# A change to a kernel

A Trainium2 kernel in raw Bass. Each change is traced through the code before it is run; then its result is given, and at the end why.

## The inputs

From the reference program:

~~~python
D_MODEL = 1024
BATCH = 1
SEQ = 256
DEPTH = 2
N_A_LAYERS = DEPTH // 2
N_B_LAYERS = DEPTH - N_A_LAYERS
RMS_EPS = 1e-6
RET_HEADS = 4
RET_QK_DIM = D_MODEL // RET_HEADS
RET_V_DIM = 2 * D_MODEL // RET_HEADS
RET_CHUNK = 128
RET_IN = 2 * RET_HEADS * RET_QK_DIM + 2 * RET_HEADS * RET_V_DIM
FFN_HIDDEN = ((8 * D_MODEL + 3 * 256 - 1) // (3 * 256)) * 256
NSA_HEADS = 16
NSA_GROUPS = 4
NSA_REP = NSA_HEADS // NSA_GROUPS
NSA_HEAD_DIM = 64
CMP_LEN = 32
CMP_STRIDE = 16
CMP_HIDDEN = 256
SEL_LEN = 64
SEL_TOPK = 16
WINDOW = 512
Q_BLOCK = 128
NSA_IN = NSA_HEADS * NSA_HEAD_DIM + 3 * NSA_HEADS
KV_SHARED_OUT = 6 * NSA_GROUPS * NSA_HEAD_DIM
REL_BUCKETS = 32
REL_MAX_DIST = 128
DEPTH_2 = 1
CTX_LEN = 256
GRID_W = 64
EPS = 1e-6
CHUNK = 128
A_GROUPS = 8
A_WIDTH = 1024
A_GROUP_DIM = A_WIDTH // A_GROUPS
N_HEADS = 16
N_KV_HEADS = 4
HEAD_DIM = 64
B_WIDTH = N_HEADS * HEAD_DIM
KV_WIDTH = N_KV_HEADS * HEAD_DIM
WINDOW_2 = 128
BLOCK = 128
ROPE_BASE = 10000.0
OFF_U = 0
def setup_inputs(seed=0):
    out = dict(first_inputs(seed))
    for name, value in second_inputs(seed + 1).items():
        if name != "x":
            out[name + "_2"] = value
    return out
def setup_inputs(seed=0):
    import zlib
    import numpy as np
    out = dict(_drawn_inputs(seed))
    spreads = {}
    factors = {'ctx_2': 8.0,
     'c_ctx_2': 8.0,
     'b_ada_2': 8.0,
     'norm1_g_2': 8.0,
     'b_merge_gate_2': 8.0,
     'gmlp_ln_g_2': 8.0,
     'gmlp_ln_b_2': 8.0,
     'b_spatial_2': 8.0,
     'attn_sink_2': 8.0,
     'w_proj_b_2': 5.398,
     'norm2_g_2': 8.0,
     'w_router_2': 3.566,
     'w_exp_gate_2': 3.777,
     'w_exp_up_2': 3.515,
     'w_exp_down_2': 3.51}
    for name, (base, spread) in spreads.items():
        noise = np.random.default_rng([zlib.crc32(name.encode()), seed]).standard_normal(out[name].shape)
        drawn = base * np.exp(spread * noise) if base else spread * noise
        out[name] = __import__('jax').numpy.asarray(drawn.astype(out[name].dtype))
    for name, factor in factors.items():
        out[name] = (out[name] * factor).astype(out[name].dtype)
    return out
~~~

## The kernel

This version passes the check below. Parts that the changes do not touch are left out, as marked.

~~~python
from contextlib import ExitStack
import numpy as np
import concourse.bass as bass
from concourse import mybir
F32 = mybir.dt.float32
F32R = mybir.dt.float32r
ALU = mybir.AluOpType
ACT = mybir.ActivationFunctionType
AX_X = mybir.AxisListType.X
P = 128
D = 1024
T = 256
DC = D // P
# ... lines 14 to 17 left out
HID = ((8 * D + 3 * 256 - 1) // (3 * 256)) * 256
PAIRS = HID // 256
# ... lines 20 to 62 left out
U_KV = U_F0 + 3 * PAIRS
U_W1 = U_KV + 6
U_NQ = U_W1 + 4
U_MIX = U_NQ + 4
ADA_UNITS = [U_MIX + i for i in (0, 1, 2, 3, 6, 7, 8, 9)]
NO_UNITS = [U_MIX + i for i in (4, 5, 10, 11)]
U_F1 = U_MIX + 12
U_IN2 = U_F1 + 3 * PAIRS
# ... lines 71 to 118 left out
def program(nc, a, out):
    ctx = ExitStack()
    with ctx:
# ... lines 122 to 169 left out
        ps = ctx.enter_context(nc.psum_tensor("ps", [P, 8, 512], F32))
# ... lines 171 to 207 left out
        o_n = at(24, DC, T)
# ... lines 209 to 337 left out
        f_hidden = sem("f_hidden")
# ... lines 339 to 343 left out
        nq_ev = sem("nq_ev")
# ... lines 345 to 353 left out
        cc_pe = sem("cmp_scores_then_turned")
        cc_dve = sem("cmp_added_less_max_scaled")
        cc_act = sem("cmp_exp_then_pT")
        s_pv = sem("s_pv")
        s_ov = sem("s_ov")
# ... lines 359 to 435 left out
        def _(sp):
# ... lines 437 to 481 left out
            for u in range(3 * PAIRS):
                if u == 3 * PAIRS - 2:
# ... lines 484 to 494 left out
            for half in range(2):
                for k in range(4 * half, 4 * half + 4):
                    load(ADA_UNITS[k], ada_v[:, k, 0:UNIT], 0)
                for u in range(2 * half, 2 * half + 2):
                    load(NO_UNITS[u], row_src(a["nsa_w_out"], u), 2)
            for u in range(5):
                load(U_F1 + u, a["ffn_units1"][u], 0)
            with sp.Fori(0, (PAIRS - 3) // 2) as i:
# ... lines 503 to 546 left out
        def split_hi(act, U, r=0):
            n = SPLIT_NO[U]
            act.wait_ge(landed[U % RING], r * (96 // RING) + 16 * (U // RING + 1))
            if n >= 2:
                taken(act, SPLIT_UNITS[n - 2], r)
            for q in range(2):
                c = slice(q * UNIT // 2, (q + 1) * UNIT // 2)
                act.activation(w_hi[:, n % 2, c], ring[U % RING][:, c], ACT.Copy).then_inc(hi_ready, 1)
        def split_lo(dve, U, r=0):
            n = SPLIT_NO[U]
            for q in range(2):
                c = slice(q * UNIT // 2, (q + 1) * UNIT // 2)
                dve.wait_ge(hi_ready, r * 12 + (2 * n + q + 1))
                dve.tensor_tensor(w_lo[:, n % 2, c], ring[U % RING][:, c], w_hi[:, n % 2, c],
                                  ALU.subtract).then_inc(lo_ready, 1)
# ... lines 562 to 578 left out
        def pair_lo(dve, x0, u, src):
            dve.wait_ge(xhi_ready, x0 + u + 1)
            c = slice(2 * (u % 4), 2 * (u % 4) + 2)
            dve.tensor_tensor(x_lo[:, c, :], src, x_hi[:, c, :], ALU.subtract).then_inc(xlo_ready, 1)
        def two_chunks(v, u):
            return v[:, 2 * u:2 * u + 2, :]
        def split_tokens_hi(act, src, ready):
            for k in range(DC):
                act.wait_ge(xn_ready, ready + k + 1)
                act.activation(x_hi[:, k, :], src[:, k, :], ACT.Copy).then_inc(xhi_ready, 1)
        def token_lo(dve, x0, src, k):
            dve.wait_ge(xhi_ready, x0 + k + 1)
            dve.tensor_tensor(x_lo[:, k, :], src[:, k, :], x_hi[:, k, :], ALU.subtract).then_inc(xlo_ready, 1)
        def acc_chunk(banks, k):
            return ps[:, banks[k // 2], (k % 2) * T:(k % 2) * T + T]
        def w_pT(hd):
            return sq[:, 4 * (hd % 2):4 * (hd % 2) + 4, :]
        def gate_unit(f, j):
            U0 = (U_F0, U_F1)[f]
            return U0 + (2 * j if j < 2 else 3 * j - 1)
        def out_unit(f, j):
            U0 = (U_F0, U_F1)[f]
            return U0 + (3 * j + 4 if j < PAIRS - 1 else 3 * PAIRS - 1)
        def gate_bank(f, j):
            return (0, 4)[f] + 2 * (j % 2)
        def hidden_of(j):
            return f_hid[:, j % 2, :].rearrange("p (c t) -> p c t", c=2)
        def head_parts(hd):
            return slice(64 * (hd % 2), 64 * (hd % 2) + 64), hd // 2, hd // (HEADS // GROUPS)
        def n_parts(S):
# ... lines 609 to 615 stand in the diff
                pe.wait_ge(landed[U % RING], r * (96 // RING) + 16 * (U // RING + 1))
            def warm(n, bank, c0):
                for _ in range(n):
                    pe.matmul(ps[:, bank, c0:c0 + P], ones[:], ones[:], start=True, stop=True)
            def norm(n):
                if n in AFTER_POST:
                    pe.wait_ge(eps_ready, AFTER_POST[n] + 1)
                    pe.matmul(ps[:, SUM_BANK[n], 0:T], ones[:], eps_r2, start=True, stop=False)
                for q in ADDED[n]:
                    if q == 0:
                        pe.wait_ge(sq_added, 2 * n + 2)
                    elif n not in POST_NO:
                        pe.wait_ge(sq_ready, 4 * n + q + 1)
                    for c in (2 * q, 2 * q + 1):
                        if q and n in POST_NO:
                            pe.wait_ge(*((sq_ready, 4 * n + 4) if c == 7 else (sq_half, POST_NO[n] + 1)))
                        mm = pe.matmul(ps[:, SUM_BANK[n], 0:T], ones[:], sq[:, c, :], start=c == 0 and n not in AFTER_POST,
                                       stop=c == 2 * ADDED[n][-1] + 1)
                mm.then_inc(ss_ready, 1)
            def turn_rs(n, i):
                pe.wait_ge(rs_ready, RS_NO[n] + 1)
                for t in range(2):
                    mm = pe.transpose(ps[:, 6, t * P:t * P + P], rs[:, t * P:t * P + P], ident)
                mm.then_inc(rt_tr, 1)
            def col_products(U, bank, place, r=0, x0=None):
                n = SPLIT_NO[U]
                hi, lo = parts_of(U)
                for b in range(2):
                    for k in range(8):
                        if b == 0 and k % 4 == 0:
# ... lines 646 to 710 left out
            def row_pair(U0, u, n, x0, banks, free=None):
                pe.wait_ge(xlo_ready, x0 + u + 1)
                row_T(U0 + u, [two_chunks(v, u % 4) for v in (x_hi, x_lo)], banks, u == 0, u == n - 1,
                      free=free if u == 0 else None)
            def bias_table(half):
                if half == 0:
                    pe.wait_ge(btab_in, BTAB_IN)
                    pe.matmul(ps[0:HEADS, 3, 0:384], rel[0:33, 0:HEADS], bucket_rows, start=True,
                              stop=True).then_inc(brow_mm, 1)
                for i in range(N_CMP // 3):
                    j = half * (N_CMP // 3) + i
                    mm = pe.matmul(ps[:, 2, i * 3 * HEADS:(i + 1) * 3 * HEADS], bucket_cmp[:, j * P:(j + 1) * P], rel[:],
                                   start=True, stop=True)
                mm.then_inc(brow_mm, 1)
            pe.wait_ge(constants_set, 1)
            hi, lo = parts_of(U_RET)
            for k in range(8):
                if k % 4 == 0:
                    pe.wait_ge(lo_ready, k // 4 + 1)
                pe.wait_ge(xlo_ready, k + 1)
                for b in range(2):
                    for i, (w, x) in enumerate(((hi, x_hi), (hi, x_lo), (lo, x_hi))):
                        mm = pe.matmul(ps[:, 5, b * T:b * T + T], w[:, k, b::2], x[:, k, :],
                                       start=k == 0 and i == 0 and b == 0, stop=k == 7 and i == 2,
                                       skip_group_check=True)
            mm.then_inc(used, 1)
            norm(N_PRE0)
            col_products(U_RET + 1, 7, lambda b, w, x: (w[:, b::2], x))
            pe.wait_ge(first_in, FIRST_IN)
            def ada(k):
# ... lines 741 to 747 stand in the diff
                mm.then_inc(used, 1)
            def ada_sum(b):
                pe.wait_ge(rt_ev, b + 1)
                pe.wait_ge(ada_add, 8 * b + 8)
                for j in range(4):
                    mm = pe.matmul(ps[32 * j:32 * j + 32, 6, :], ones[:, 0:32], ada_accs[b][:, 512 * j:512 * j + 512],
                                   start=True, stop=True)
                mm.then_inc(ada_tr, 1)
            def ada_turn(i, bank):
                pe.wait_ge(ada_ev, i + 1)
                for m in range(4):
                    mm = pe.transpose(ps[:, bank, m * P:m * P + P], ada_rows[:, m * P:m * P + P], ident)
                mm.then_inc(ada_tr, 1)
            for u in range(2, 8):
                pe.wait_ge(qk_rot, u - 1)
                col_products(U_RET + u, 5 + 2 * (u % 2), lambda b, w, x: (w[:, b::2], x))
                if u == 2:
                    turn_rs(N_PRE0, 0)
            for u in range(8):
                if u == 2:
                    pe.wait_ge(qk_rot, 8)
                if u >= 4 and u % 2 == 0:
                    pe.wait_ge(v_ev, u - 2)
                wide_tok(U_RET + 8 + u, ((2, 3), (5, 7))[u // 2 % 2], u % 2)
            def g_unit(u):
                pe.wait_ge(*((g_sc, u - 1) if u >= 2 else (v_ev, 7 + u)))
                col_T(U_RET + 16 + u, 5 + 2 * (u % 2))
            def scores(hd):
                pe.wait_ge(qk_done, 2 * hd + 2)
# ... lines 777 to 783 left out
                                   start=c == 0, stop=c == 1)
                mm.then_inc(sc_mm, 1)
            scores(0)
            for hd in range(RET_HEADS):
                g_unit(2 * hd)
                pe.wait_ge(sc_ev, hd + 1)
                pe.wait_ge(v_ev, 8)
                if hd:
                    pe.wait_ge(on_ev, hd)
                for e in range(4):
                    o = ps[:, 2 + e // 2, (e % 2) * T:(e % 2) * T + T]
                    c0 = hd * RET_V + e * P
                    pe.matmul(o, v_r[:, 0, c0:c0 + P], sT[:, hd % 2, 0:T], start=e % 2 == 0, stop=False,
                              skip_group_check=True)
                    mm = pe.matmul(o[:, P:T], v_r[:, 1, c0:c0 + P], sT[:, hd % 2, T:T + P], start=False, stop=True,
                                   skip_group_check=True)
                mm.then_inc(o_mm, 1)
                g_unit(2 * hd + 1)
                if hd == 0:
                    ada_sum(0)
                elif hd == 1:
                    ada_turn(0, 6)
                if hd + 1 < RET_HEADS:
                    scores(hd + 1)
                pe.wait_ge(osq_added, hd + 1)
                for e in range(2):
                    mm = pe.matmul(ps[:, 4, 0:T], ones[:], sq[:, e, :], start=e == 0, stop=e == 1)
                mm.then_inc(oss, 1)
            for u in range(8):
                row_pair(U_RO, u, 8, X_RO, ACC[N_POST0], ((g_sc, 7), None, (g_sc, 8), (oroot, 4)))
            norm(N_POST0)
            pe.wait_ge(on_ev, 4)
            bias_table(0)
            def ffn(f, U0, x0, n):
                base, acc = f * PAIRS, ACC[(N_POSTF0, N_POSTF1)[f]]
                def gu(U, j, r=0):
                    if j >= 2:
                        pe.wait_ge(f_gate, r * 2 + (base + j - 1))
                    col_T(U, gate_bank(f, j), r)
                    if j >= 2:
                        pe.wait_ge(f_hidden, r * 2 + (base + j - 1))
                    col_T(U + 1, gate_bank(f, j) + 1, r)
                def o(U, j, r=0, first=False):
                    pe.wait_ge(flo_ready, r * 2 + (f * (PAIRS - 1) + j + 1))
                    row_T(U, (f_hi, f_lo), acc, first, False, r)
                pair_products(U0, (gate_bank(f, 0), gate_bank(f, 0) + 1), by_feature, x0, n)
                if f == 0:
                    pe.wait_ge(brow_ev, 1)
                    pe.wait_ge(cbias_ev, 1)
                else:
                    pe.wait_ge(ctx_act, 4)
                    pe.wait_ge(lgc_ev, 1)
                gu(U0 + 2, 1)
                pe.wait_ge(root_ready, n + 1)
                o(U0 + 4, 0, first=True)
                with pe.Fori(0, (PAIRS - 3) // 2) as i:
                    for c in range(2):
                        gu(U0 + 5 + 3 * c, 2 + c, i)
                        o(U0 + 7 + 3 * c, 1 + c, i)
                gu(U0 + 29, 10)
                o(U0 + 31, 9)
                pe.wait_ge(xlo_ready, (X_H0, X_H1)[f] + 1)
                row_T(U0 + 32, [two_chunks(v, 0) for v in (x_hi, x_lo)], acc, False, True)
            ffn(0, U_F0, X_F0, N_PREF0)
            norm(N_POSTF0)
            bias_table(1)
            warm(10, 1, 0)
# ... lines 851 to 891 left out
            def n_scores(p):
                if p:
                    pe.wait_ge(s_add, 2 * p)
                if p % 2 == 0:
                    pe.wait_ge(nq_ev, p // 2 + 2)
                heads = [head_parts(2 * p + odd) for odd in range(2)]
                for odd, (pp, ch, g) in enumerate(heads):
                    pe.matmul(ps[:, 2 * odd, :], q_n[pp, ch, P:T], kd[pp, :, g, :], start=True, stop=True)
                for odd, (pp, ch, g) in enumerate(heads):
                    pe.matmul(ps[:, 2 * odd + 1, 0:T], q_n[pp, ch, 0:P], kd[pp, :, g, 0:P], start=True,
                              stop=True).then_inc(s_mm, 1)
            def cmp_scores(b):
                pe.wait_ge(nq_ev, 2 * b + 3)
# ... lines 905 to 921 left out
            pe.wait_ge(nq_ev, 1)
# ... lines 923 to 931 left out
            n_scores(0)
            half_unit(U_NQ + 1, 7, 1)
            n_scores(1)
# ... lines 935 to 943 left out
            def n_turn(hd):
                S = n_s[hd % 4]
                pe.wait_ge(s_p, hd + 1)
                if hd:
                    pe.wait_ge(s_trev, hd)
                for br in range(2):
                    late = S[:, br * T:br * T + T]
                    early = S[:, 512 + br * P:512 + br * P + P]
                    pe.transpose(ps[:, 4 + br, 0:P], early, ident)
                    pe.transpose(ps[:, 4 + br, P:T], late[:, 0:P], ident)
                    mm = pe.transpose(ps[:, 4 + br, T:T + P], late[:, P:T], ident)
                mm.then_inc(s_tr, 1)
            def n_values(p):
                pe.wait_ge(s_trev, 2 * p + 2)
                if p % 4 == 0:
                    pe.wait_ge(cc_act, 2 * (p // 4) + 2)
                if p:
                    pe.wait_ge(s_ov, p)
                outs = []
                for odd in range(2):
                    pp, ch, g = head_parts(2 * p + odd)
                    outs.append((odd, ps[pp, 6, 0:T], slice(g * HD, g * HD + HD), g))
                for br in range(2):
                    for odd, o, d, g in outs:
                        pe.matmul(o, v_n[:, br, 0, d], n_pT[(2 * p + odd) % 4][:, br, 0:T], start=br == 0, stop=False,
                                  skip_group_check=True)
                    for odd, o, d, g in outs:
                        pe.matmul(o[:, P:T], v_n[:, br, 1, d], n_pT[(2 * p + odd) % 4][:, br, T:T + P], start=False, stop=False,
                                  skip_group_check=True)
                rows = slice(32 * (p % 4), 32 * (p % 4) + 32)
                pe.matmul(ps[:, 6, 0:T], vc[rows, p // 4, :], n_pc[rows, p // 4, :], start=False, stop=True,
                          skip_group_check=True).then_inc(s_pv, 2)
            def out_unit(u):
                row_pair(NO_UNITS[u] - u, u, 4, X_NO, ACC[N_POST1])
            pe.wait_ge(nq_ev, 3)
            half_unit(U_NQ + 2, 7, 0)
            pe.wait_ge(c_kvev, 3)
            cmp_scores(0)
            half_unit(U_NQ + 2, 7, 1)
            n_turn(0)
            n_scores(2)
            pe.wait_ge(nq_ev, 4)
            half_unit(U_NQ + 3, 7, 0)
            n_turn(1)
            half_unit(U_NQ + 3, 7, 1)
            cmp_turn(0)
            n_turn(2)
            n_scores(3)
# ... lines 992 to 997 stand in the diff
            n_turn(5)
            n_values(2)
# ... lines 1000 to 1018 stand in the diff
            pe.wait_ge(s_add, HEADS)
            out_unit(0)
            n_turn(14)
            out_unit(1)
            n_turn(15)
            n_values(6)
            ada(4)
            ada(5)
            n_values(7)
            ada(6)
            ada(7)
            out_unit(2)
            ada_turn(2, 7)
            out_unit(3)
            norm(N_POST1)
            pe.wait_ge(ctx_act, 3)
            for c in range(8):
                mm = pe.matmul(ps[:, 6, 0:T], ones[:], ctx_sq[:, c, :], start=c == 0, stop=c == 7)
            mm.then_inc(ctx_mm, 1)
            pe.wait_ge(wr_set, 2)
            pe.matmul(ps[:, 7, 0:EXPERTS], ones[:], wr_sum, start=True, stop=False, skip_group_check=True)
            by_half = gs2.rearrange("p (i m c) -> p c i m", i=2, c=2)
            for b in range(2):
                for half in range(2):
                    pe.matmul(ps[64 * half:64 * half + 64, 7, 16 + 8 * b:24 + 8 * b], ident[:, b::2],
                              by_half[:, half], start=False, stop=True, skip_group_check=True)
            pe.transpose(ps[0:DC, 7, 64:64 + P], mod[:, 0, 40:48], ident).then_inc(brow_mm, 1)
            ffn(1, U_F1, X_F1, N_PREF1)
            norm(N_POSTF1)
            def keys(src, bank):
                for b in range(2):
                    for k in range(8):
                        mm = pe.matmul(ps[:, bank, b * T:b * T + T], slot8(U_K)[:, k, b * P:b * P + P], src[:, k, :],
                                       start=k == 0, stop=k == 7)
                return mm
            def values(src, bank, t, ks):
                for k in ks:
                    mm = pe.matmul(ps[:, bank, t * T:t * T + T], src[:, k, t * P:t * P + P],
                                   slot8(U_V)[:, k, :], start=k == 0, stop=k == 7)
                return mm
            pe.wait_ge(ctx_ready, 2)
            take(U_K)
# ... lines 1061 to 1210 left out
            warm(20, 6, 0)
# ... lines 1212 to 1216 left out
            warm(2, 6, 0)
# ... lines 1218 to 1223 left out
            warm(5, 6, 0)
# ... lines 1225 to 1246 left out
            def expert(e):
# ... lines 1248 to 1290 left out
                for w in range(8, 12):
                    last = e * E_UNITS + w == E_LOADS - 1
                    if last:
                        warm(10, 5, 0)
# ... lines 1295 to 1312 left out
            warm(2, 5, 0)
            moe(EXPERTS)
        @block.scalar
        def _(act):
# ... lines 1317 to 1357 left out
            split_hi(act, U_RET + 1)
# ... lines 1359 to 1366 left out
            for u in range(2, 10):
                split_hi(act, U_RET + u)
            act.wait_ge(rt_ev, 1)
            for u in range(8):
# ... lines 1371 to 1376 left out
                split_hi(act, U_RET + 10 + u)
# ... lines 1378 to 1391 left out
            for hd in range(RET_HEADS - 1):
                g_out(2 * hd)
                split_hi(act, U_RET + 18 + 2 * hd)
                o_squares(hd)
                g_out(2 * hd + 1)
                split_hi(act, U_RET + 19 + 2 * hd)
# ... lines 1398 to 1401 left out
            split_hi(act, U_RO)
# ... lines 1403 to 1409 left out
            split_hi(act, U_RO + 1)
            pair_hi(act, 1, two_chunks(o_r, 1))
            o_root(3)
            for u in range(2, 8):
                split_hi(act, U_RO + u)
# ... lines 1415 to 1418 left out
            def post(n, last, U):
                act.activation(table_of[:], ones[:, 0:1], ACT.Sqrt)
                split_hi(act, U)
# ... lines 1422 to 1443 left out
            def ffn(f, n, between=None):
                base, hbase = f * PAIRS, f * (PAIRS - 1)
# ... lines 1446 to 1448 left out
                def hidden_hi(j, r=0):
                    act.wait_ge(f_hidden, r * 2 + (base + j + 1))
                    if j:
                        taken(act, out_unit(f, j - 1), r)
                    act.activation(f_hi, hidden_of(j), ACT.Copy).then_inc(fhi_ready, 1)
                def silu_and_split(j, r=0):
                    split_hi(act, out_unit(f, j - 1), r)
                    silu(j, r)
                    split_hi(act, gate_unit(f, j + 1), r)
                    split_hi(act, gate_unit(f, j + 1) + 1, r)
                    hidden_hi(j, r)
                split_hi(act, gate_unit(f, 1))
# ... lines 1461 to 1464 left out
                split_hi(act, gate_unit(f, 1) + 1)
# ... lines 1466 to 1470 left out
                with act.Fori(0, (PAIRS - 3) // 2) as i:
                    silu_and_split(2, i)
                    silu_and_split(3, i)
                split_hi(act, out_unit(f, 9))
                silu(10)
                split_hi(act, out_unit(f, 10))
                act.wait_ge(f_hidden, base + 11)
# ... lines 1478 to 1483 left out
            split_hi(act, U_KV + 2)
# ... lines 1485 to 1488 left out
            split_hi(act, U_KV + 3)
            split_hi(act, U_KV + 4)
            for u in (1, 3):
# ... lines 1492 to 1502 left out
                if u == 1:
                    split_hi(act, U_KV + 5)
# ... lines 1505 to 1513 left out
            split_hi(act, U_NQ)
# ... lines 1515 to 1517 left out
            split_hi(act, U_NQ + 1)
# ... lines 1519 to 1522 left out
            act.activation(gates[:, :, 4:6], ps[:, 4, 0:96].rearrange("p (t n r) -> p n t r", t=2, r=3)[:, :, :, 0],
                           ACT.Exp, scale=-1.0).then_inc(nq_ev, 1)
# ... lines 1525 to 1528 left out
            def q_out(u):
                taken(act, U_NQ + u)
                act.activation(q_n[:, 2 * u:2 * u + 2, :],
                               ps[:, 5 if u == 0 else 7, :].rearrange("p (c t) -> p c t", c=2), ACT.Copy,
                               scale=HD ** -0.5).then_inc(nq_ev, 1)
            for u in range(2):
                q_out(u)
                split_hi(act, U_NQ + 2 + u)
            def n_exp(hd):
                S, s = n_s[hd % 4], st[:, hd % 4, :]
                act.wait_ge(s_add, hd + 1)
                for i, part in enumerate([S[:, 0:T], S[:, T:512], S[:, 512:640], S[:, 640:768]]):
                    ins = act.activation(part, part, ACT.Exp, scale=-1.0, bias=s[:, 6 + i:7 + i],
                                         accum_out=s[:, 12 + i:13 + i])
                ins.then_inc(s_exp, 1)
            def n_pout(hd):
                act.wait_ge(s_tr, hd + 1)
                if hd >= 4:
                    act.wait_ge(s_pv, hd - hd % 2 - 2)
                act.activation(n_pT[hd % 4], ps[:, 4:6, 0:384], ACT.Copy).then_inc(s_trev, 1)
            def cmp_exp(b):
                act.wait_ge(cc_dve, 3 * b + 2)
                v = n_c.rearrange("p t h n -> p (t h n)")
                act.activation(v, v, ACT.Exp).then_inc(cc_act, 1)
            def cmp_pout(b):
                act.wait_ge(cc_pe, 2 * b + 2)
                act.activation(n_pc[:, b, :], cmp_place(b), ACT.Copy).then_inc(cc_act, 1)
            def o_hi(u):
                act.wait_ge(s_ov, 2 * u + 2)
                pair_hi(act, u, two_chunks(o_n, u))
            n_exp(0)
            n_exp(1)
            n_exp(2)
            q_out(2)
            n_pout(0)
            n_exp(3)
            cmp_exp(0)
            n_pout(1)
            n_exp(4)
            q_out(3)
            cmp_pout(0)
            n_pout(2)
            n_exp(5)
            n_pout(3)
            split_hi(act, NO_UNITS[0])
            n_exp(6)
            n_pout(4)
            n_exp(7)
            cmp_exp(1)
            n_pout(5)
            split_hi(act, NO_UNITS[1])
            n_exp(8)
            n_pout(6)
            n_pout(7)
            n_exp(9)
            n_exp(10)
            cmp_pout(1)
            n_pout(8)
            n_exp(11)
            n_pout(9)
            n_exp(12)
            n_pout(10)
            o_hi(0)
            n_exp(13)
            n_pout(11)
            o_hi(1)
            n_exp(14)
            n_pout(12)
            n_exp(15)
            n_pout(13)
            n_pout(14)
            o_hi(2)
            n_pout(15)
            act.dma_start(ctxn, a["ctxT"].rearrange("(k p) t -> p k t", p=P)).then_inc(ctx_in, 16)
            split_hi(act, NO_UNITS[2])
            o_hi(3)
            split_hi(act, NO_UNITS[3])
            ada_rows_out(2, 7)
            act.wait_ge(ctx_in, 16)
            for q in range(2):
                ins = act.activation(ctx_sq[:, 4 * q:4 * q + 4, :], ctxn[:, 4 * q:4 * q + 4, :], ACT.Square)
            ins.then_inc(ctx_act, 1)
            post(N_POST1, U_F1 - 1, U_F1)
            tokens_hi(N_POST1, "ffn_pre1")
            def mixer_loads():
                act.dma_start(ln_g, a["gmlp_ln_g_2"].partition_broadcast(P)).then_inc(ln_in, 16)
                act.dma_start(ln_b, a["gmlp_ln_b_2"].partition_broadcast(P)).then_inc(ln_in, 16)
                act.dma_start(bs, a["b_spatial_2"].partition_broadcast(P)).then_inc(ln_in, 16)
                act.dma_start(ws, a["w_spatialT"]).then_inc(ln_in, 16)
            ffn(1, N_PREF1, mixer_loads)
            post(N_POSTF1, U_IN2 - 1, U_IN2)
            squares(N_IN2, of_h, lambda q: (h_ready, POST[N_POSTF1] + 2 * q + 2))
            act.wait_ge(ctx_mm, 2)
            act.activation(kw_raw[:, 1, :], ps[:, 7, :], ACT.Copy).then_inc(kc_ev, 1)
            roots(N_IN2)
            split_tokens_hi(act, xn, XN[N_IN2])
            act.wait_ge(ctx_mm, 3)
            act.activation(vw_tok[:, 2:4, :], ps[:, 6, :].rearrange("p (t n) -> p t n", t=2),
                           ACT.Copy).then_inc(vw_ev, 1)
            for u in range(4):
                taken(act, U_IN2 + u)
                if u % 2:
                    for t in range(2):
                        act.activation(va[:, t, 512 * (u // 2):512 * (u // 2) + 512], ps[:, 2 * (u // 2) + t, :],
                                       ACT.Gelu_apprx_tanh).then_inc(va_ev, 1)
                split_hi(act, U_IN2 + u + 2)
            taken(act, U_K)
            act.activation(kw_raw[:, 0, :], ps[:, 7, :], ACT.Copy).then_inc(qw_ev, 1)
            split_hi(act, U_UA)
# ... lines 1638 to 1643 left out
            split_hi(act, U_UA + 1)
            for u in range(4):
# ... lines 1646 to 1649 left out
                split_hi(act, U_UA + 2 + u)
# ... lines 1651 to 1659 left out
            for u in range(4):
# ... lines 1661 to 1663 left out
                split_hi(act, U_Q + 2 + u)
# ... lines 1665 to 1693 left out
            for hd in range(HEADS):
# ... lines 1695 to 1703 left out
                if hd % 2 == 0 and p < 7:
                    split_hi(act, U_G + 2 + p if p < 6 else U_PA)
            act.wait_ge(s_tr, 2 * HEADS)
            act.activation(w_pT(15)[:, 2:4, :], ps[:, 1, :].rearrange("p (k t) -> p k t", k=2), ACT.Copy).then_inc(s_trev, 1)
            for u in range(4):
                act.wait_ge(ya_done, u + 1)
                pair_hi(act, u, two_chunks(ya, u))
                if u == 0:
                    split_hi(act, U_PA + 1)
            act.wait_ge(s_ov, 16)
            for u in range(4):
                split_hi(act, U_PA + 2 + u)
# ... lines 1716 to 1721 left out
            for u in range(3):
                split_hi(act, U_PB + 2 + u)
            for u in range(4):
                act.wait_ge(merged, u + 1)
                pair_hi(act, u, two_chunks(gb, u))
                if u == 0:
                    split_hi(act, U_WO + 1)
            split_hi(act, U_WO + 2)
            split_hi(act, U_WO + 3)
# ... lines 1731 to 1769 left out
        def _(dve):
# ... lines 1771 to 1940 left out
            def ffn(f, n, between=None):
                base, hbase = f * PAIRS, f * (PAIRS - 1)
# ... lines 1943 to 1952 left out
                def hidden(j, r=0):
                    dve.wait_ge(f_sc, r * 2 + (base + j + 1))
                    taken(dve, gate_unit(f, j) + 1, r)
                    dve.tensor_tensor(f_hid[:, j % 2, :], f_silu[:, j % 2, :], ps[:, gate_bank(f, j) + 1, :],
                                      ALU.mult).then_inc(f_hidden, 1)
# ... lines 1958 to 1960 left out
                def hidden_and_split(j, r=0):
                    gate(j, r)
                    split_lo(dve, out_unit(f, j - 1), r)
# ... lines 1964 to 1990 left out
                if f == 0:
                    for j in range(2, PAIRS - 1):
                        hidden_and_split(j)
                else:
                    with dve.Fori(0, (PAIRS - 3) // 2) as i:
# ... lines 1996 to 2002 left out
                split_lo(dve, out_unit(f, 9))
                silu_scale(10)
                hidden(10)
                split_lo(dve, out_unit(f, 10))
# ... lines 2007 to 2077 left out
            def cmp_factors(b):
                flat = n_c.rearrange("p t h n -> p (t h) n")
                dve.wait_ge(cc_act, 2 * b + 1)
# ... lines 2081 to 2087 left out
            def n_max(hd):
                S, s, b = n_s[hd % 4], st[:, hd % 4, :], 2 * (hd % 2)
                late, early = n_parts(S)
                dve.wait_ge(s_mm, hd + 1)
                if hd >= 4:
                    dve.wait_ge(s_tr, hd - 3)
                for r in range(2):
                    dve.tensor_tensor_reduce(out=late[:, r, :], in0=ps[:, b, r * T:r * T + T], in1=bias[:, hd, :],
                                             scale=-1.0, scalar=LEAST, op0=ALU.add, op1=ALU.min,
                                             accum_out=s[:, 6 + r:7 + r])
                for r in range(2):
                    ins = dve.tensor_tensor_reduce(out=early[:, r, :], in0=ps[:, b + 1, r * P:r * P + P],
                                                   in1=bias[:, hd, P:T], scale=-1.0, scalar=LEAST, op0=ALU.add,
                                                   op1=ALU.min, accum_out=s[:, 8 + r:9 + r])
                ins.then_inc(s_add, 1)
            def n_factors(hd):
                s = st[:, hd % 4, :]
                dve.wait_ge(s_exp, hd + 1)
                finished(dve.scalar_tensor_tensor(out=s[:, 18:22], in0=s[:, 12:16], scalar=TINY, in1=gates[:, hd, 0:4],
                                                  op0=ALU.max, op1=ALU.mult))
                dve.reciprocal(s[:, 24:28], s[:, 18:22]).then_inc(s_fac, 1)
            def o_out(dst, ch, n0):
                dve.wait_ge(s_pv, n0 + 2 * ch + 2)
                dve.tensor_copy(dst[:, ch, :], ps[:, 6, 0:T]).then_inc(s_ov, 1)
            n_max(0)
            n_max(1)
            dve.wait_ge(nq_ev, 1)
            finished(dve.tensor_scalar(gates[:], gates[:], 1.0, None, ALU.add))
            cmp_kv()
            def o_lo(u):
                pair_lo(dve, X_NO, u, two_chunks(o_n, u))
            n_max(2)
            n_factors(0)
            n_max(3)
            cmp_max(0)
            split_lo(dve, U_NQ + 3)
            n_factors(1)
            n_max(4)
            cmp_factors(0)
            n_factors(2)
            n_max(5)
            n_factors(3)
            n_max(6)
            o_out(o_n, 0, 0)
            n_factors(4)
            n_max(7)
            cmp_max(1)
            n_factors(5)
            n_max(8)
            cmp_factors(1)
            o_out(o_n, 1, 0)
            n_factors(6)
            n_max(9)
            n_factors(7)
            split_lo(dve, NO_UNITS[0])
            o_out(o_n, 2, 0)
            n_max(10)
            n_factors(8)
            split_lo(dve, NO_UNITS[1])
            n_max(11)
            n_factors(9)
            n_max(12)
            o_out(o_n, 3, 0)
            n_factors(10)
            n_max(13)
            o_lo(0)
            n_factors(11)
            n_max(14)
            o_out(o_n, 4, 0)
            n_factors(12)
            n_max(15)
            o_lo(1)
            n_factors(13)
            o_out(o_n, 5, 0)
            n_factors(14)
            o_lo(2)
            n_factors(15)
            o_out(o_n, 6, 0)
            split_lo(dve, NO_UNITS[2])
            o_out(o_n, 7, 0)
            o_lo(3)
            split_lo(dve, NO_UNITS[3])
            ada_out(2, 0, 7, 2)
            dve.wait_ge(ada_mod, 3)
            for i, (row, o, name) in enumerate(((0, 8, "norm1"), (1, 8, "norm1"), (0, 32, "norm2"))):
                ins = dve.scalar_tensor_tensor(out=gain[:, i, :], in0=mod[:, row, o:o + 8], scalar=1.0,
                                               in1=col(name), op0=ALU.add, op1=ALU.mult)
            ins.then_inc(gains_set, 1)
            dve.wait_ge(gains_set, 1)
            dve.wait_ge(rest_in, REST_IN)
            by_k = [v.unsqueeze(2).to_broadcast([P, DC, EXPERTS]) for v in (mod[:, 0, 24:32], gain[:, 2, :])]
            dve.tensor_tensor(wr_shifted, w_router, by_k[0], ALU.mult).then_inc(wr_set, 1)
            dve.tensor_tensor(wr_gained[:, :, 0:EXPERTS], w_router, by_k[1], ALU.mult)
            dve.tensor_copy(gs2[:, 0:8], gain[:, 2, :])
            dve.tensor_copy(gs2[:, 8:16], mod[:, 0, 24:32])
            dve.wait_ge(wr_set, 1)
            dve.tensor_reduce(wr_sum, wr_shifted.rearrange("p k e -> p e k"), AX_X, ALU.add).then_inc(wr_set, 1)
            def mod_norm(n, x0, src, dst, i, row, o):
                inverse(n)
                for k in range(11):
                    if k < 8:
                        dve.scalar_tensor_tensor(out=dst[:, k, :], in0=src[:, k, :], scalar=gain[:, i, k:k + 1],
                                                 in1=rs[:], op0=ALU.mult, op1=ALU.mult).then_inc(mod_scaled, 1)
                    if 1 <= k < 9:
                        dve.wait_ge(mod_scaled, k)
                        dve.tensor_scalar(dst[:, k - 1, :], dst[:, k - 1, :], mod[:, row, o + k - 1:o + k], None,
                                          ALU.add).then_inc(xn_ready, 1)
                    if k >= 3:
                        token_lo(dve, x0, dst, k - 3)
            dve.wait_ge(gains_set, 1)
# ... lines 2198 to 2305 left out
            for hd in range(HEADS):
# ... lines 2307 to 2313 left out
                if hd % 2 == 1:
                    if hd >= 3:
                        o_out(o_w, (hd - 3) // 2, HEADS)
# ... lines 2317 to 2321 left out
            for u in range(4):
                pair_lo(dve, X_PA, u, two_chunks(ya, u))
                if u == 0:
                    o_out(o_w, 7, HEADS)
# ... lines 2326 to 2462 left out
        def _(pool):
            rests = [(early[:, 0:640], a["early_weights"]), (smalls[:], a["late_weights"]),
                     (sink[:], a["attn_sink_2"].partition_broadcast(P))]
            assert len(rests) * 16 == REST_IN
            for u in range(8):
                pool.wait_ge(qk_rot, u + 1)
                dst = (q_r if u % 2 == 0 else k_r)[:, u // 2, :, :].rearrange("p c t -> p (c t)")
                pool.tensor_tensor(dst, rot[:, u % 2, 0, :], rot[:, u % 2, 1, :], ALU.add).then_inc(qk_done, 1)
            for u in range(8):
                pool.wait_ge(g_ev, u + 1)
                pool.wait_ge(on_ev, u // 2 + 1)
                v = o_r[:, 2 * u:2 * u + 2, :].rearrange("p c t -> p (c t)")
                pool.tensor_tensor(v, v, gs[u % 4], ALU.mult).then_inc(og_done, 1)
            pool.wait_ge(ada_ev, 1)
            for dst, src in rests:
                pool.dma_start(dst, src).then_inc(rest_in, 16)
            pool.wait_ge(brow_ev, 1)
            pool.dma_start(bias_dram, bias_rows.unsqueeze(1).to_broadcast([HEADS, P, 384])).then_inc(turned_out, 16)
            for hd in range(HEADS):
                s = st[:, hd % 4, :]
                pool.wait_ge(s_fac, hd + 1)
                for i, part in enumerate(n_parts(n_s[hd % 4])):
                    ins = pool.tensor_tensor(part, part, s[:, 24 + 2 * i:26 + 2 * i].unsqueeze(2)
                                             .to_broadcast([P, 2, part.shape[2]]), ALU.mult)
                ins.then_inc(s_p, 1)
            pool.wait_ge(gains_set, 1)
            pool.wait_ge(lgc_ev, 1)
            pool.dma_start(gate_dram.rearrange("(c p) -> c p", p=P), gate_rows).then_inc(turned_out, 16)
            pool.wait_ge(ctx_inv, 1)
            for q in range(2):
                c = ctxn[:, 4 * q:4 * q + 4, :]
                for i, (v, op) in enumerate(((ctx_rs.unsqueeze(1), ALU.mult),
                                             (gain[:, 1, 4 * q:4 * q + 4].unsqueeze(2), ALU.mult),
                                             (mod[:, 1, 4 * q:4 * q + 4].unsqueeze(2), ALU.add))):
                    if i:
                        pool.wait_ge(ctx_step, 2 * q + i)
                    pool.tensor_tensor(c, c, v.to_broadcast([P, 4, T]), op).then_inc(ctx_step if i < 2 else ctx_ready, 1)
            for hd in range(HEADS):
                S = w_s[hd % 4]
                pool.wait_ge(s_inv, hd + 1)
                pool.tensor_tensor(S, S, st[:, hd % 4, 24:26].unsqueeze(2).to_broadcast([P, 2, 512]),
                                   ALU.mult).then_inc(s_p, 1)
            pool.wait_ge(turned_out, 32)
            pool.wait_ge(pick_set, 3)
            def expert(e):
                p = wpick[:, :, e * CAP:(e + 1) * CAP]
                if e:
                    pool.wait_ge(ep_tr, e)
                pool.tensor_copy(pcur, p.unsqueeze(2).to_broadcast([P, 2, 4, CAP])).then_inc(cur_set, 1)
            expert(0)
            pool.wait_ge(xe_mm, 16)
            for half in range(2):
                pool.dma_start(g2h[64 * half:64 * half + 64, :],
                               gate_dram[512 * half:512 * half + 512].partition_broadcast(64)).then_inc(turned_out, 16)
            pool.dma_start(final_gain[:], a["final_gain"].partition_broadcast(P)).then_inc(rest_in, 16)
            for e in range(1, EXPERTS):
                expert(e)
def rotary_tables():
    f = np.float32
    pos = np.arange(T, dtype=f)
    theta = (f(1.0) / f(10000.0) ** np.linspace(0.0, 1.0, RET_QK // 2, dtype=f)).astype(f)
    ret = (theta[:, None] * pos[None, :]).astype(f)
    freq = (f(10000.0) ** (-np.arange(0, HD // 2, 2, dtype=f) / f(HD // 2))).astype(f)
    tok = np.arange(T)
    rows = freq[:, None] * (tok // GRID_W).astype(f)[None, :]
    cols_ = freq[:, None] * (tok % GRID_W).astype(f)[None, :]
    rope = np.tile(np.concatenate([rows, rows, cols_, cols_], axis=0), (2, 1)).astype(f)
# ... lines 2530 to 2559 left out
def kernel(**inputs):
# ... lines 2561 to 2577 left out
    def ffn_units(w1, w2):
# ... lines 2579 to 2583 left out
        for j in range(2, PAIRS):
            units += gate_and_up(j) + down(j - 1)
        return np.stack(units + down(PAIRS - 1))
# ... lines 2587 to 2627 left out
~~~

## The check

Each version is built for the chip and then run in the instruction-level simulator with its race detector on. The run must end, and the outputs must be finite and agree with the reference within bounds. A version can fail by a data race, a semaphore race, a deadlock, NaN or inf, wrong values, a read of memory that it has not written, or a refusal by the build. The simulator fills memory that was never written with NaN and refuses most reads of bytes that still belong to an earlier tile.

## Change 1, to the kernel above

~~~diff
--- before.py
+++ after.py
@@ -609,7 +609,7 @@
             return (S[:, 0:512].rearrange("p (r j) -> p r j", r=2),
                     S[:, 512:768].rearrange("p (r j) -> p r j", r=2))
         def cmp_place(b):
-            return ps[:, (6, 7)[b], 0:T]
+            return ps[:, 6, b * T:b * T + T]
         @block.tensor
         def _(pe):
             def take(U, r=0):
@@ -741,7 +741,7 @@
                 U = ADA_UNITS[k]
                 take(U)
                 if k == 0:
-                    pe.wait_ge(cc_act, 4)
+                    pe.wait_ge(nq_ev, 5)
                 for j in range(4):
                     mm = pe.matmul(ps[32 * j:32 * j + 32, 7, :], cs[:, k, :], ring[U % RING][:, 512 * j:512 * j + 512],
                                    start=k == 0, stop=k == 7)
@@ -992,6 +992,7 @@
             n_turn(3)
             n_values(0)
             cmp_scores(1)
+            ada(0)
             n_turn(4)
             n_scores(4)
             n_values(1)
@@ -1000,19 +1001,18 @@
             n_scores(5)
             n_turn(6)
             cmp_turn(1)
+            ada(1)
             n_turn(7)
             n_values(3)
             n_scores(6)
             n_turn(8)
+            ada(2)
             n_turn(9)
-            ada(0)
-            ada(1)
             n_turn(10)
             n_scores(7)
             n_values(4)
-            ada(2)
+            n_turn(11)
             ada(3)
-            n_turn(11)
             n_turn(12)
             n_values(5)
             n_turn(13)
~~~

### Trace

1. The diff, hunk by hunk.
 - `cmp_place(b)`: for b=0 it stays bank 6, columns 0:256. For b=1 it moves from bank 7 to bank 6, columns 256:512.
 - `ada(0)`: its wait changes from `cc_act` 4 to `nq_ev` 5. The bank is 7 in both.
 - `ada(0)` now follows `cmp_scores(1)`.
 - `ada(1)` follows `cmp_turn(1)`, and `ada(2)` sits between `n_turn(8)` and `n_turn(9)`.
 - `n_turn(11)` now precedes `ada(3)`.

2. Is bank 7 free when `ada(0)` writes it? `nq_ev` gets 1 from the gate Exp and 1 from each `q_out`, so 5 means `q_out(3)` has read bank 7. That is the last reader of `half_unit(U_NQ + 3, 7, ...)`. With `cmp_place(1)` gone from bank 7, no printed access lies between it and `ada_rows_out(2, 7)`. Column-tiled `start=k == 0` clears bank 7 only, so the gate is adequate for what is printed.

3. Could the earlier `ada` calls starve? The order of units on PE is still NQ 3, ADA 0, 1, 2, 3, then `out_unit(0)`, and this matches the load order `ADA_UNITS[k]` for k 0 to 3, then NO 0 and 1. `take(U)` needs only a load whose slot was freed by earlier units, all of which PE has already consumed. For `nq_ev` 5, ACT reaches `q_out(3)` after `n_exp(4)`, and `cmp_scores(1)` already waits for `nq_ev` 2*1+3 = 5. No new cycle appears. `n_turn(11)` before `ada(3)` waits for `s_p` 12 and `s_trev` 11, neither of which depends on `ada(3)`.

4. Bytes in bank 6: `n_values` writes `ps[pp, 6, 0:T]` and `o_out` reads `ps[:, 6, 0:T]`. The new place is 256:512, so no bytes overlap. The hazard is therefore the bank itself. The Trainium skill's PSUM page says two different engines on one bank and quadrant collide even at disjoint columns, and that ordering must be by bank and quadrant.

5. Do the has_written bits hurt? The `start=br == 0` matmuls in `n_values` clear bank 6's bits but leave the data at 256:512 alone. Each `n_values` group ends before `cmp_turn(1)` is issued, so a transpose there cuts no open sum. This point closes on the order of the PE calls.

6. Is `cmp_pout(1)` ordered against the PE writes to bank 6? ACT waits for `cc_pe` 2*1+2 = 4 and then reads `cmp_place(1)`, bank 6 on all 128 partitions. The PE calls after `cmp_turn(1)` are `ada(1)`, `n_turn(7)`, `n_values(3)`. The latter writes bank 6 on both 64-partition halves, then on all partitions with the `vc` matmul. Its waits for p=3 are:
 - `pe.wait_ge(s_trev, 8)`;
 - no `cc_act` wait, as 3 % 4 is not 0;
 - `pe.wait_ge(s_ov, 3)`.
 
7. Does either wait imply that `cmp_pout(1)` is over? `s_trev` 8 comes from `n_pout(7)`. On ACT the order is `n_pout(7)`, `n_exp(9)`, `n_exp(10)`, `cmp_pout(1)`, so the eighth increment precedes the copy. `s_ov` 3 comes from DVE `o_out(o_n, 2, 0)`, which waits for `s_pv` 6 and follows `n_factors(7)`. That needs `s_exp` 8 only, from `n_exp(7)`, also ahead of the copy. Nothing orders `n_values(3)` after the ACT read. The first gate that covers it is `cc_act` 4 in `n_values(4)`, one call too late. In the old layout the read was in bank 7, and `ada(0)` held `cc_act` 4 for it. This is an unordered PE write and ACT read of one bank in all quadrants.

8. The other side, `cmp_turn(1)` against DVE: PE issues it after `n_values(2)`, `n_scores(5)` (`s_add` 10, `n_max(9)`) and `n_turn(6)` (`s_p` 7, from `n_factors(6)`). DVE runs `n_max(9)`, `n_factors(7)`, the split of NO 0, and only then `o_out(o_n, 2, 0)`, which reads bank 6. These waits leave that read free to coincide with the transposes. The body of `cmp_turn` is left out, so an `s_ov` wait inside it cannot be excluded. The body of `cmp_scores` is left out too; whether its scores use `cmp_place(1)` beside `o_out(o_n, 0, 0)` stays open.

9. Weighing: the bank 7 gate and the moved loads hold. The fault that rests wholly on printed waits is `cmp_pout(1)` reading bank 6 while `n_values(3)` may write it. The likely earlier conflict is `cmp_turn(1)` against `o_out(o_n, 2, 0)`. Both are PSUM bank conflicts, with no bytes shared and values otherwise sound. The forecast is a data race report; the remaining doubt is whether the detector judges by bank across disjoint columns.

Verdict before the run: it fails with a data race (chance of passing: 9 in 100).

### Result

The version failed with a data race.

~~~text
PsumBankConflict: PSUM bank conflict (core 0): DVE READ(ps) and the earlier PE WRITE(ps) both use PSUM bank 6, partitions 0-31, and nothing orders them: the earlier instruction is PE instruction #3650 and engine DVE is only synchronized with PE instructions through #3642.
Prior Instruction I-3712 :  PE Matmult out=[dt.float32@ps_set+3552:[[4096, 128], [1, 32]]] in=[dt.float32@dense_ring_and_tables_set+16352:[[16384, 128], [1, 32]], dt.float32@arena_set+1920:[[15872, 128], [1, 128]]] start_tensor_calc=True stop_tensor_calc=True tile_size=(128, 128) tile_position=(0, 0)  update:S[cmp_scores_then_turned]++1
Current Instruction I-11401 : DVE TensorCopy wait:S[s_pv]>=2 out=[dt.float32@arena_set+6144:[[15872, 128], [1, 256]]] in=[dt.float32@ps_set+3072:[[4096, 128], [1, 256]]]  update:S[s_ov]++1
~~~

## Trying a fix

Step 8 left open whether the scores of `cmp_scores(1)` meet `o_out(o_n, 0, 0)`, and they do: 3552 is 6 * 512 + 480, bank 6. PE instruction #3650 follows the `s_pv` 2 increment, through which alone DVE is synchronized. `cmp_place(1)` set it off; every later bank 6 hand-over needs a wait too.

~~~diff
--- before.py
+++ after.py
@@ -992,8 +992,10 @@
             n_turn(3)
             n_values(0)
+            pe.wait_ge(s_ov, 1)
             cmp_scores(1)
             ada(0)
             n_turn(4)
             n_scores(4)
+            pe.wait_ge(cc_dve, 5)
             n_values(1)
             n_turn(5)
@@ -1001,7 +1003,9 @@
             n_scores(5)
             n_turn(6)
+            pe.wait_ge(s_ov, 3)
             cmp_turn(1)
             ada(1)
             n_turn(7)
+            pe.wait_ge(cc_act, 4)
             n_values(3)
             n_scores(6)
~~~

PE now waits for the last reader before each bank 6 write: `s_ov` 1, `cc_dve` 5 (likely both counts of `cmp_max(1)`), `s_ov` 3, `cc_act` 4. The risk is a deadlock. `o_out(o_n, 2, 0)` needs only `n_values(2)` and earlier turns, and `cmp_pout(1)` needs `n_turn(7)` and `n_max(10)`, whose scores are already issued. The left-out bodies of `cmp_max` and `cmp_turn` leave some doubt; a pass is likely. Chance of passing: 87 in 100.

The patched version passed the check.

The pass bears out the four waits together; none was tested alone, nor was the patched version run on a chip. They cure the fault and keep bank 6 and the early `ada` calls, giving up overlap of PE with the readers. That `cc_dve` 5 ends the reads is a guess at left-out lines. "needs only `n_values(2)` and earlier turns" is false: `n_max(9)` needs `n_scores(4)`, and the split of NO 0 comes first.

## Why change 1 failed

The deciding rule is in the message and the Trainium skill's PSUM page: ordering goes by bank and quadrant, disjoint columns included. Before the change `cmp_place(1)` lay in bank 7, away from the value products, and `cc_act` 4 kept `ada(0)` off it until `cmp_pout(1)` had read. By that page a chip that overlaps the two raises a collision error and mostly returns wrong data to the reader; not run.

The trace in hindsight. Step 4 decided it: the bank, not the bytes. Step 8 left the reported pair open because the body of `cmp_scores` is left out, and the message settles it as a conflict. Step 9 falls short in "The likely earlier conflict is `cmp_turn(1)` against `o_out(o_n, 2, 0)`": that pair does come before the one of steps 6 and 7 in PE order, but the pair met first is the one left open in step 8. The race of steps 6 and 7 stands on its waits but was not reported by a run. Step 7 is false in "The first gate that covers it is `cc_act` 4 in `n_values(4)`": `n_turn(9)` comes earlier and waits for `s_trev` 9, which `n_pout(8)` raises after `cmp_pout(1)` on ACT. That wait is still after `n_values(3)`, so the race remains. Step 5 is false in "Each `n_values` group ends before `cmp_turn(1)` is issued": only groups 0 to 2 do, and groups 3 to 7 start later. Its conclusion that the transposes cut no open sum holds by the order of the PE calls. The patched version keeps `cmp_place(1)` in bank 6 and orders these three pairs, with `s_ov` 1 before `cmp_scores(1)`, `s_ov` 3 before `cmp_turn(1)` and `cc_act` 4 before `n_values(3)`. Step 9's doubt about disjoint columns is settled: the detector judges by bank and partitions, not by columns.

To carry over. When a PSUM result moves into free columns of another bank, list every access of the moved result from its first write, here the scores before the turn and the copy, and every engine's other accesses to that bank. Require that waits, direct or in a chain, order each pair on different engines that shares a 32-partition quadrant.
